# A change to a kernel

A Trainium2 kernel in raw Bass. Each change is traced through the code before it is run; then its result is given, and at the end why.

## The inputs

From the reference program:

~~~python
D_MODEL = 1024
BATCH = 1
SEQ = 1024
DEPTH = 1
DEC_BATCH = 1
DEC_SEQ = 512
PAST_LEN = 128
MIX_WIDTH = D_MODEL
HEAD_DIM = 64
D_FOURIER = MIX_WIDTH // 2
D_LRU = MIX_WIDTH - D_FOURIER
N_FOURIER_HEADS = D_FOURIER // HEAD_DIM
N_LRU_HEADS = D_LRU // HEAD_DIM
D_IN = D_FOURIER + 2 * D_LRU
CONV_WIDTH = 4
CONV_PAD_LEFT = 2
CONV_PAD_RIGHT = CONV_WIDTH - 1 - CONV_PAD_LEFT
LRU_C = 8.0
D_FF = 4 * D_MODEL
N_MOD = 6
EPS = 1e-6
kernel_name = "hybrid_fnet_rglru_adaln_encoder"
_drawn_inputs = setup_inputs
def setup_inputs(seed: int = 0) -> dict:
    key = jax.random.key(seed)
    ks = jax.random.split(key, 24)
    f32 = jnp.float32
    nrm = lambda k, shape, scale: (jax.random.normal(k, shape, f32) * scale).astype(f32)
    a0 = jax.random.uniform(ks[18], (DEPTH, 2, D_LRU), f32, 0.9, 0.999)
    return {
        "x_prompt": nrm(ks[0], (BATCH, SEQ, D_MODEL), 1.0),
        "x_sample": nrm(ks[1], (DEC_BATCH, DEC_SEQ, D_MODEL), 1.0),
        "c_prompt": nrm(ks[2], (BATCH, D_MODEL), 1.0),
        "c_sample": nrm(ks[3], (DEC_BATCH, D_MODEL), 1.0),
        "g_mix": 1.0 + nrm(ks[4], (DEPTH, D_MODEL), 0.02),
        "g_mlp": 1.0 + nrm(ks[5], (DEPTH, D_MODEL), 0.02),
        "w_mod": nrm(ks[6], (DEPTH, D_MODEL, N_MOD * D_MODEL), 0.5 * D_MODEL ** -0.5),
        "b_mod": nrm(ks[7], (DEPTH, N_MOD * D_MODEL), 0.02),
        "w_in": nrm(ks[8], (DEPTH, D_MODEL, D_IN), D_MODEL ** -0.5),
        "w_fourier": nrm(ks[9], (DEPTH, N_FOURIER_HEADS, HEAD_DIM, HEAD_DIM), HEAD_DIM ** -0.5),
        "conv_w": nrm(ks[10], (DEPTH, CONV_WIDTH, D_LRU), 0.5),
        "conv_b": nrm(ks[11], (DEPTH, D_LRU), 0.02),
        "w_rgate": nrm(ks[12], (DEPTH, 2, N_LRU_HEADS, HEAD_DIM, HEAD_DIM), HEAD_DIM ** -0.5),
        "b_rgate": nrm(ks[13], (DEPTH, 2, N_LRU_HEADS, HEAD_DIM), 0.02),
        "w_igate": nrm(ks[14], (DEPTH, 2, N_LRU_HEADS, HEAD_DIM, HEAD_DIM), HEAD_DIM ** -0.5),
        "b_igate": nrm(ks[15], (DEPTH, 2, N_LRU_HEADS, HEAD_DIM), 0.02),
        "lru_lambda": jnp.log(a0) - jnp.log1p(-a0),
        "w_out": nrm(ks[16], (DEPTH, MIX_WIDTH, D_MODEL), MIX_WIDTH ** -0.5),
        "w_ff1": nrm(ks[17], (DEPTH, D_MODEL, D_FF), D_MODEL ** -0.5),
        "w_ff2": nrm(ks[19], (DEPTH, D_FF, D_MODEL), D_FF ** -0.5),
        "g_final": 1.0 + nrm(ks[20], (D_MODEL,), 0.02),
    }
def setup_inputs(seed=0):
    import zlib
    import numpy as np
    out = dict(_drawn_inputs(seed))
    spreads = {}
    factors = {'g_mix': 8.0,
     'g_mlp': 18.057,
     'conv_b': 3.863,
     'b_rgate': 23.038,
     'b_igate': 8.0,
     'g_final': 8.049}
    for name, (base, spread) in spreads.items():
        noise = np.random.default_rng([zlib.crc32(name.encode()), seed]).standard_normal(out[name].shape)
        drawn = base * np.exp(spread * noise) if base else spread * noise
        out[name] = __import__('jax').numpy.asarray(drawn.astype(out[name].dtype))
    for name, factor in factors.items():
        out[name] = (out[name] * factor).astype(out[name].dtype)
    return out
~~~

## The kernel

This version passes the check below. Parts that the changes do not touch are left out, as marked.

~~~python
from contextlib import ExitStack
import numpy as np
import concourse.bass as bass
from concourse import mybir
F32 = mybir.dt.float32
F32R = mybir.dt.float32r
ALU = mybir.AluOpType
ACT = mybir.ActivationFunctionType
AX = mybir.AxisListType
P = 128
CH = 512
SEQS = (1024, 512)
# ... lines 13 to 39 left out
P1, P5, P6, P2, P7, P3, P4 = range(7)
U2, C11, B11, C22, B22, C12, B12, T1, T3, T2, T4 = range(1, 12)
HI_ORDER = ((P1, P2, P3, P5, P6, P7, P4), (P1, P5, P6, P2, P3, P7, P4))
# ... lines 43 to 53 left out
SUM_AT = ({P5: 1, P6: 2, P7: 3, P4: 4}, {P5: 1, P6: 2, P4: 3, P7: 4})
# ... lines 55 to 80 left out
def build_encoder(nc, vec_d, xT_d, w_mod_d, w_mod1_d, w_in_d, w_gate_d, w_four_d, w_out_d, w_ff1_d, w_ff2_d,
# ... lines 82 to 352 left out
    w1_sum, w1_hi_done, w1_lo_done = sem("w1_sum"), sem("w1_hi_done"), sem("w1_lo_done")
# ... lines 354 to 423 left out
    def _(sp):
# ... lines 425 to 524 left out
        def load_w2(n):
            j, g = divmod(n, GF)
            for at, b in enumerate(W2_PARTS[j]):
                m = first_load(n) + at
                if m < RAWS:
                    sp.wait_ge(ff1_mm, 7 * (NJ - 1) + (P1, P7, P7, P3, P7, P6)[m] + 1)
# ... lines 531 to 539 left out
        def load_hin(n):
            j, g = divmod(n, GF)
            if n < 3:
                sp.wait_ge(ff1_mm, 7 * (NJ - 1) + (P5, P3, P6)[n] + 1)
# ... lines 544 to 627 left out
    def _(pe):
# ... lines 629 to 859 left out
        def ff1_product(q, i):
            o = 7 * q + i
            own = 2 * (q % 2)
            buf = {P1: own, P6: own, P7: own, P4: own, P5: 1, P2: 2 - own, P3: 3}[i] * 2 * CH
# ... lines 864 to 875 left out
            elif i == P3:
                after(pe, hid_step, NHID * (q - 1) + C12)
            else:
                pe.wait_ge(ff1_copy, 4 * q + {P6: 1, P7: 2, P4: 3}[i])
            _, c0, c1 = JOBS[q]
            parts = [part for part in range(2) if c0 <= CH * part < c1]
            for part in parts:
# ... lines 883 to 886 left out
                for kk in range(FT):
                    w = slice(kk * P, (kk + 1) * P)
                    m = three_more(out, w1_hi[o % 4][:, w], w1_lo[o % 4][:, w], v_hi[:, kk], v_lo[:, kk],
                                   i in (P1, P5, P2, P3) and kk == 0, kk == FT - 1)
# ... lines 891 to 972 left out
    def _(act):
# ... lines 974 to 1257 left out
        def token_hi(i, part):
            v, v_hi, _ = token_operand(i, part)
            if i in (P1, P2, P3):
                act.wait_ge(hhi_done, (2 * NN if part else NN + (2 if i == P3 else 1)) * KD)
# ... lines 1262 to 1264 left out
        def split_w1_hi(q, i):
            o = 7 * q + i
            if o < 4:
                act.wait_ge(out_mm, 2 * KD + 3)
            else:
                act.wait_ge(ff1_mm, o - 3)
            if i in (P1, P2, P4):
                b = {P1: A11, P2: A12, P4: A22}[i]
                act.wait_ge(ld_w1[b], 16 * (q + 1))
                src = w1_raw[b]
            else:
                act.wait_ge(w1_sum, 4 * q + {P5: 1, P6: 2, P7: 3, P3: 4}[i])
                src = w1_s2 if i == P6 else w1_s[o % 4]
            act.activation(w1_hi[o % 4][:], src[:], ACT.Copy).then_inc(w1_hi_done, 1)
# ... lines 1279 to 1296 left out
        for n in range(NN, 2 * NN):
# ... lines 1298 to 1303 left out
            for k in range(1, KD):
# ... lines 1305 to 1307 left out
                elif n == NN + 2 and k == 2:
                    token_hi(P3, 0)
                    split_w1_hi(0, P1)
                    token_hi(P5, 0)
                elif n == NN + 2 and k == 3:
                    token_hi(P6, 0)
                elif n == NN + 2 and k == 4:
                    token_hi(P7, 0)
                    split_w1_hi(0, P5)
                elif n == NN + 2 and k == 5:
                    split_w1_hi(0, P6)
                    split_w1_hi(0, P2)
                elif n == NN + 2 and k == 6:
                    token_hi(P4, 0)
                square(n, k)
        def split_w2_hi(n):
            m = first_load(n)
            if n < 2:
                act.wait_ge(ff1_mm, 7 * (NJ - 1) + (P1, P7)[n] + 1)
            else:
                act.wait_ge(ff2_mm, NU * (n - 1))
            if W2_ADDS[n // GF]:
                act.wait_ge(w2_sum, sums_before(n + 1))
            else:
                act.wait_ge(ld_w2[m % RAWS], loaded(m))
            m += 2 if n // GF == 1 else 0
            act.activation(w2_hi[n % 2][:], w2_raw[m % RAWS][:], ACT.Copy).then_inc(w2_hi_done, 1)
        def split_hin_hi(n):
            act.wait_ge(ld_hin[n % 3], 16 * (n // 3 + 1))
            if n < 2:
                act.wait_ge(ff1_mm, 7 * (NJ - 1) + (P6, P3)[n] + 1)
            elif n == 2:
                for j in range(7):
                    act.wait_ge(st_hid[j], 16 * NJ)
            else:
                act.wait_ge(ff2_mm, NU * (n - 2))
            act.activation(hin_hi[n % 3][:], hin[n % 3][:], ACT.Copy).then_inc(hin_hi_done, 1)
        def fin_square(h, e):
            d = FT * (1 - e // 4) + DD[e % 4]
            j = (3, 4, 5, 6)[2 * h + e // 4]
            act.wait_ge(ff2_evac, NU * j + (e - 3 if h and e > 3 else UNITS_OF[e % 4]))
            if e == 0:
                after(act, norm_mm, (2 * NN + h) * h)
            elif e > 2:
                act.wait_ge(fin_added, 7 * h + e - 2)
            elif h > 0:
                act.wait_ge(fin_added, 7)
            size = CH if h and e > 3 else HTOK
            act.activation((fin_acc if e == 0 else fin_sq[e % 2])[:, 0:size], x2[:, d, h * HTOK:h * HTOK + size],
                           ACT.Square).then_inc(fin_sqd, 1)
        def small_square(u, i):
            d = DD[2 * u] + i
            if u == 1 and i == 0:
                act.wait_ge(last_evac, 1)
            else:
                act.wait_ge(ff2_evac, NU * 6 + 5 + u)
            act.activation(fin_b[:, 2 * u + i], x2[:, d, HTOK + CH:T], ACT.Square).then_inc(small_sqd, 1)
        def fin_root(h):
            act.wait_ge(norm_mm, 2 * NN + h + 1)
            after(act, rstd_done, (2 * NN + h) * h)
            act.activation(sd_half[:], bank[6][:, 0:6], ACT.Sqrt, bias=eps[:], scale=1.0 / D).then_inc(sd_done, 1)
        ff1_out(0, P1, S_B11, T1)
        split_w1_hi(0, P7)
        root(2 * NN - 1)
        diagonals(2 * NN - 1)
        split_w1_hi(0, P3)
        ff1_out(0, P6, S_T3, T2)
        split_w1_hi(0, P4)
        modulate(2 * NN - 1, range(4))
        split_w1_hi(1, P1)
        ff1_out(0, P7, S_B22, T2)
        modulate(2 * NN - 1, range(4, KD))
        token_hi(P1, 1)
        split_w1_hi(1, P5)
        token_hi(P5, 1)
        split_w1_hi(1, P6)
        first_relu_square(S_B11, B11, 1)
        first_relu_square(S_T3, B12, 3)
        ff1_out(0, P4, S_B21, T4)
        for q in range(1, NJ):
            ff1_out(q, P1, S_B11, T1)
            if q == 1:
                token_hi(P6, 1)
                split_w1_hi(1, P2)
# ... lines 1392 to 1397 stand in the diff
            split_w1_hi(q, P3)
            ff1_out(q, P6, S_T3, T2)
            split_w1_hi(q, P4)
            if q == 1:
                ff1_out(q, P7, S_B22, T2)
            if q + 1 < NJ:
                split_w1_hi(q + 1, P1)
            else:
                split_w2_hi(0)
                split_hin_hi(0)
            if q > 1:
                ff1_out(q, P7, S_B22, T2)
            if q + 1 < NJ:
                split_w1_hi(q + 1, P5)
                split_w1_hi(q + 1, P6)
            if q == REST:
                split_w1_hi(q + 1, P2)
            ff1_out(q, P4, S_B21, T4)
            if q + 1 < NJ and q != REST:
                split_w1_hi(q + 1, P2)
        for n in range(NSTEP):
            if n + 1 < NSTEP - 1:
                split_w2_hi(n + 1)
                split_hin_hi(n + 1)
            if n in (17, 21):
                for e in range(4):
                    fin_square((n - 17) // 4 // 2, 4 * ((n - 17) // 4) + e)
            elif n == 22:
                fin_root(0)
            elif n == 25:
                split_hin_hi(n + 2)
                for e in range(3):
                    fin_square(1, e)
                split_w2_hi(n + 2)
                fin_square(1, 3)
                for d in range(KD - NPOOL, KD):
                    act.wait_ge(fin_sqd, KD + 4)
                    act.activation(x2[:, d, HTOK:HTOK + CH], x2[:, d, HTOK:HTOK + CH], ACT.Identity,
                                   scale=vec[:, V_GFIN + d:V_GFIN + d + 1]).then_inc(scaled, 1)
                for d in range(KD - NSMALL, KD):
                    act.activation(x2[:, d, HTOK + CH:T], x2[:, d, HTOK + CH:T], ACT.Identity,
                                   scale=vec[:, V_GFIN + d:V_GFIN + d + 1]).then_inc(scaled, 1)
        for e in range(4, 8):
            fin_square(1, e)
        act.wait_ge(norm_mm, 2 * NN + 2)
        act.activation(fin_diag[:, 0:CH], bank[6][:], ACT.Sqrt, bias=eps[:], scale=1.0 / D).then_inc(sd_done, 1)
        act.wait_ge(big_r, 1)
        act.activation(bank[6][:], fin_r[:], ACT.Copy).then_inc(big_ps, 1)
        for u in range(2):
            for i in range(2):
                small_square(u, i)
        act.wait_ge(norm_mm, 2 * NN + 3)
        act.activation(sd_half[:, 0:2], bank[7][:, 0:2], ACT.Sqrt, bias=eps[:], scale=1.0 / D).then_inc(sd_done, 1)
        act.wait_ge(norm_bc, 2 * NN + 3)
        act.activation(fin_s[:], bank[3][:, 0:QC], ACT.Copy).then_inc(small_r, 1)
    @block.vector
    def _(dve):
        own = [0]
        def mark(ins):
            own[0] += 1
            ins.then_inc(dve_own, 1)
            return own[0]
        def chain(ins):
            own[0] += 1
            ins.then_inc(dve_own, 1)
            dve.wait_ge(dve_own, own[0])
        def add_square(n, k):
            after(dve, sq_added, adds_v(n) + k - 1)
            dve.wait_ge(sq_done, n * KD + k + 1)
            dve.tensor_tensor(n_acc[:], n_acc[:], n_sq[k % 2][:], ALU.add).then_inc(sq_added, 1)
        def rstd(n):
            dve.wait_ge(sd_done, n + 1)
            after(dve, rstd_done, n)
            dve.reciprocal(rc[:], sd[:]).then_inc(rc_done, 1)
        def amplitude(dst, g, scale):
            for s in range(2):
                m = dve.scalar_tensor_tensor(dst[:, :, s], mod[:, scale, :, s], 1.0, vec[:, g:g + KD], ALU.add,
                                             ALU.mult)
            m.then_inc(amp_set, 1)
        def mod_columns(r):
            dve.wait_ge(mod_tr, NQ + r)
            src = bank[NBK][:].rearrange("p (b i h s) -> p i h b s", b=4, i=2, h=2)
            bm = vec[:, V_BMOD + 2 * r * KD:V_BMOD + 2 * (r + 1) * KD].rearrange("p (i h b) -> p i h b", i=2, h=2)
            dst = mod[:, 2 * r:2 * r + 2, :, :].rearrange("p i (h b) s -> p i h b s", h=2)
# ... lines 1482 to 1774 left out
        def token_sum(step, part):
            v = {i: token_operand(i, part)[0] for i in range(7)}
            dve.wait_ge(hhi_done, (2 * NN - 1 + part) * KD)
            after(dve, op_sum, 4 * part + SUM_AT[part][(P5, P6, P7, P4)[step - 1]] - 1)
            if step == 1:
                dve.wait_ge(st_x[1 if part else 0], 16)
                m = dve.tensor_tensor(v[P5], v[P7], v[P1], ALU.subtract)
            elif step == 2:
                if part == 0:
                    dve.wait_ge(st_x[2], 16)
                m = dve.tensor_tensor(v[P6], v[P3], v[P5], ALU.subtract)
            elif step == 3:
                m = dve.tensor_tensor(v[P7], v[P3], v[P7], ALU.subtract)
# ... lines 1788 to 1791 left out
        def token_lo(i, part):
# ... lines 1793 to 1795 left out
            dve.wait_ge(op_sum, 4 * part + {P1: 1, P5: 2, P6: at[P4], P2: at[P4], P7: at[P7], P3: at[P7], P4: at[P4]}[i])
# ... lines 1797 to 1829 left out
        def hid_out(q, step):
# ... lines 1831 to 1847 left out
            elif step == C12:
                dve.wait_ge(ff1_mm, 7 * q + P3 + 1)
# ... lines 1850 to 1878 left out
        def w1_add(q, i):
            o = 7 * q + i
            dve.wait_ge(ff1_mm, o - 3)
            dve.wait_ge(w1_sum, 4 * q + (2 if i == P7 else 3))
            if i == P7:
# ... lines 1884 to 1951 left out
        token_lo(P7, 0)
        rstd(2 * NN - 1)
        token_lo(P3, 0)
# ... lines 1955 to 1972 left out
        token_lo(P7, 1)
        token_lo(P3, 1)
        token_lo(P4, 1)
        hid_out(0, T4)
        for q in range(1, NJ):
# ... lines 1978 to 1983 left out
            if q == REST:
                w1_add(q + 1, P7)
                w1_add(q + 1, P3)
# ... lines 1987 to 2037 left out
    def _(pool):
# ... lines 2039 to 2077 left out
        def w1_add(q, i):
# ... lines 2079 to 2098 left out
            elif i == P7:
# ... lines 2100 to 2112 left out
        def w2_split_lo(n):
            m = first_load(n) + (2 if n // GF == 1 else 0)
            if n < 2:
                pool.wait_ge(ff1_mm, 7 * (NJ - 1) + (P2, P3)[n] + 1)
# ... lines 2117 to 2120 left out
        for q in range(NJ):
# ... lines 2122 to 2127 left out
            if q != REST + 1:
                w1_add(q, P7)
                w1_add(q, P3)
            w1_split_lo(q, P7)
            w1_split_lo(q, P3)
# ... lines 2133 to 2193 left out
~~~

## The check

Each version is built for the chip and then run in the instruction-level simulator with its race detector on. The run must end, and the outputs must be finite and agree with the reference within bounds. A version can fail by a data race, a semaphore race, a deadlock, NaN or inf, wrong values, a read of memory that it has not written, or a refusal by the build. The simulator fills memory that was never written with NaN and refuses most reads of bytes that still belong to an earlier tile.

## Change 1, to the kernel above

~~~diff
--- before.py
+++ after.py
@@ -1392,6 +1392,8 @@
                 first_relu_square(S_B22, B22, 5)
                 token_hi(P2, 1)
                 token_hi(P3, 1)
+                split_w1_hi(1, P7)
+                split_w1_hi(1, P3)
                 token_hi(P7, 1)
                 token_hi(P4, 1)
             split_w1_hi(q, P7)
~~~

### Trace

1. There is one hunk, on the scalar queue inside `for q in range(1, NJ)`, in the `q == 1` block. It adds `split_w1_hi(1, P7)` and `split_w1_hi(1, P3)` before `token_hi(P7, 1)`. Touched are `w1_hi[3]`, `w1_hi[0]`, `w1_s[3]`, `w1_s[0]`, and the semaphores `ff1_mm`, `w1_sum` and `w1_hi_done`. Nothing is removed.

2. Indices. `P1, P5, P6, P2, P7, P3, P4 = range(7)` gives P7 = 4 and P3 = 5. For q = 1, `o = 7 * q + i` is 11 and 12, so the slots are 11 % 4 = 3 and 12 % 4 = 0. The added calls wait `ff1_mm` >= 8 and >= 9, and `w1_sum` >= 7 and >= 8.

3. Can the earlier position deadlock? `ff1_mm` >= 8 is the product (1, P1), whose output `ff1_out(1, P1, ...)` is already taken up earlier in this trip. `ff1_mm` >= 9 is (1, P5). Its weight high part and token high part were issued before the loop by `split_w1_hi(1, P5)` and `token_hi(P5, 1)`. The vector queue's `w1_add` shows the same `ff1_mm` >= `o - 3` condition for sums. The remaining waits of product (1, P5) are left out. No printed line makes (1, P5) depend on `token_hi(P7, 1)` or `token_hi(P4, 1)`, the only two calls the new waits now precede. No cycle appears in the printed lines.

4. Are the new calls a move or an addition? The line after the block, `split_w1_hi(q, P7)`, is at the loop's level and unguarded, and is followed by `split_w1_hi(q, P3)`. At q = 1 both run again. So the scalar queue issues: split P2, split P7 (new), split P3 (new), token P7, token P4, split P7 again, split P3 again, then `ff1_out(1, P6, ...)` and split P4. For q = 2 onward each product is split once.

5. Count `w1_hi_done` by hand. Job 0 gives 7. Then (1, P1), (1, P5), (1, P6) give 10, and (1, P2) gives 11. The new P7 gives 12 and the new P3 gives 13. These equal o + 1, the natural count. The repeated P7 gives 14, the repeated P3 gives 15, and the real (1, P4) gives 16 where the unmodified order gave 14. From there on the semaphore runs two ahead. The consumers' wait lines are left out, but a count of one increment per product is what `.then_inc(w1_hi_done, 1)` makes in the starting kernel, so a consumer of product o can only be waiting for a value up to o + 1 if its wait is tied to that product.

6. What orders the repeated write of `w1_hi[3]` with its readers? Its waits are `ff1_mm` >= 8 and `w1_sum` >= 7, both already passed by the first P7 split. They protect slot 3 against product 7, the slot's previous user, but not against product 11. After the first P7 split, `w1_hi_done` = 12 lets the readers of product 11 go. One is the Pool queue's `w1_split_lo(q, P7)`; its body is left out, though a low part is formed with the high part. The other is PE, through `three_more(out, w1_hi[o % 4][:, w], ...)`, which certainly reads `w1_hi[3]`. The second ACTIVATE writes the same bytes with no wait for `ff1_mm` >= 12.

7. Does something between close it? Between the two P7 splits stand the new P3 split, which waits only `ff1_mm` >= 9 and `w1_sum` >= 8, and `token_hi(P7, 1)` and `token_hi(P4, 1)`. P7 and P4 are outside `if i in (P1, P2, P3)`, so they do not take the `hhi_done` wait; further lines are left out, but those operands come from token sums, not from product 11. The engines run as independent instruction streams joined only by semaphores, as the Trainium skill's architecture page states, so scalar order gives no order against PE or Pool. The rewritten value is the same as the old if `w1_s[3]` is intact, but the accesses remain unordered. The same holds for the repeated P3 on `w1_hi[0]` with product 12.

8. Does the surplus reach a later product? Product 13, (1, P4), in slot 1 would be awaited at 14, which the repeated P7 reaches before `split_w1_hi(1, P4)` has written `w1_hi[1]`. The PE read and the Pool split could then meet the write unordered, or read the old product 9. From job 2 on every such wait is met two splits early. This is a second data race, with wrong values possible behind it.

9. Is it a semaphore race? All printed increments of `w1_hi_done` come from one queue in order, and the Trainium skill's PSUM page calls the scalar queue strict FIFO. So no two unordered increments compete.

10. Weighing. Operand legality and space are unchanged, since the new calls reuse existing instructions. The repeated splits rewrite `w1_hi[3]` and `w1_hi[0]` with nothing ordering them against that product's readers, and the early counts release later readers too. Extra increments loosen waits, so deadlock is unlikely; wrong values would come after the detector's report. The forecast is a data race on the `w1_hi` slots in job 1.

Verdict before the run: it fails with a data race (chance of passing: 4 in 100).

### Result

The version failed with a data race.

~~~text
RaceCondition: Single-core race (core 0)
READ(w1_s3_221) without proper synchronization with prior op WRITE(w1_lo3_217) which is Pool instruction #72, but this READ is only synchronized with Pool instructions through #71.
Prior Instruction I-13133 :  PL TensorTensor wait:S[w1_hi_done]>=12 out=[dt.float32r@w1_lo3_217_set:[[512, 128], [1, 512]]] in=[dt.float32@w1_s3_221_set:[[512, 128], [1, 512]], dt.float32r@w1_hi3_213_set:[[512, 128], [1, 512]]] op=AluOpType.subtract  update:S[w1_lo_done]++1
Current Instruction I-10516 : ACT Activation wait:S[w1_sum]>=7 out=[dt.float32r@w1_hi3_213_set:[[512, 128], [1, 512]]] in=[dt.float32@w1_s3_221_set:[[512, 128], [1, 512]], 0, 1, 0] func=ActivationFunctionType.Copy  update:S[w1_hi_done]++1
~~~

## Trying a fix

Steps 4 and 6 found the repeated P7 split. It is the current ACT read of w1_s3, passed at w1_sum >= 7; the prior Pool write of w1_lo3 (likely shared bytes) was released at w1_hi_done >= 12 by the first split. The unguarded P7 and P3 calls must skip q == 1.

~~~diff
--- before.py
+++ after.py
@@ -1397,6 +1397,7 @@
                 token_hi(P7, 1)
                 token_hi(P4, 1)
-            split_w1_hi(q, P7)
-            split_w1_hi(q, P3)
+            if q != 1:
+                split_w1_hi(q, P7)
+                split_w1_hi(q, P3)
             ff1_out(q, P6, S_T3, T2)
             split_w1_hi(q, P4)
~~~

Each job 1 product is then split once, in the order P2, P7, P3, P4, so w1_hi_done reaches 12, 13 and 14 as its readers expect, and the early placement stays. The risk is a deadlock from waiting for ff1_mm >= 9 before token_hi(P7, 1). The failing run reached the second P7 split, which stands behind both added calls in the scalar queue, so that risk is small. Chance of passing: 93 in 100.

The patched version passed the check.

The run confirms that one split per product at `q == 1` clears the report and that the early position does not deadlock; no chip ran it. The patch cures the fault, adds no order and keeps the whole change, giving up only the duplicate calls. That `w1_s3` and `w1_lo3` share bytes, and that readers expect 13 and 14, rest on left-out lines.

## Why change 1 failed

The rule is that a write and another engine's access to the same bytes need a semaphore wait between them; it comes from the message, and the Trainium skill's architecture page agrees that engines meet only at semaphores. Before the change each product of job 1 was split once, behind `ff1_mm` >= `o - 3`, which covers the slot's previous user.

A chip is exposed too: the rewrite carries equal bytes only while the source is intact, and the two surplus increments can let a consumer waiting for `o + 1` start before its split.

The trace in hindsight. Step 6 decided it, resting on the duplicate of step 4 and the count of step 5, and these steps hold. Its Pool reader was inferred from a left-out body; the message confirms that instruction's wait and its read of `w1_hi3`.

Step 7 made equal bytes depend on an intact `w1_s[3]`. The message pairs a read of that tensor with a write of `w1_lo3`, so if the two share bytes, the second copy may take low parts and the values may be wrong. Step 10 placed the race on the `w1_hi` slots; the pair that the message reports is on `w1_s3` and `w1_lo3`, which the trace did not foresee, though it comes from the same second split.

Step 3 left some waits of product (1, P5) open; the patched version keeps the early position and ends. Step 8 rests on left-out waits, and no run showed an early release of product 13. In the patched version P7, P3 and P4 give 12, 13 and 14.

To carry over. When a call that refills a slot and increments a counting semaphore is moved earlier in one loop trip, check that the old call is skipped in that trip. A second call repeats waits already met and puts every later count ahead.
